# A change to a kernel

A Trainium2 kernel in Tile for eight cores. Each change is traced through the code before it is run; then its result is given, and at the end why.

## The inputs

From the reference program:

~~~python
D_MODEL = 1024
BATCH = 1
SEQ = 1024
DEPTH = 2
GRID_W = 64
CTX_LEN = 256
EPS = 1e-6
Q_BLOCK = 128
ROPE_THETA = 10000.0
F32 = jnp.float32
POOL_WINDOWS = (2, 4, 8, 16)
POOL_GROUP = D_MODEL // 8
POOL_WIDTH = POOL_GROUP * len(POOL_WINDOWS)
DIFF_HEADS = 4
DIFF_HEAD_DIM = 64
DIFF_V_DIM = 2 * DIFF_HEAD_DIM
DIFF_QK_WIDTH = DIFF_HEADS * 2 * DIFF_HEAD_DIM
DIFF_WIDTH = DIFF_HEADS * DIFF_V_DIM
AB_IN_WIDTH = POOL_WIDTH + 2 * DIFF_QK_WIDTH + DIFF_WIDTH
AB_OUT_WIDTH = POOL_WIDTH + DIFF_WIDTH
MLA_HEADS = 16
MLA_NOPE = 64
MLA_ROPE = 32
MLA_QK = MLA_NOPE + MLA_ROPE
MLA_V = 64
MLA_Q_RANK = 384
MLA_KV_RANK = 256
FFN_HIDDEN = -(-(8 * D_MODEL) // (3 * 256)) * 256
N_AB = (DEPTH + 1) // 2
N_MLA = DEPTH // 2
kernel_name = "hybrid_pool_diffattn_mla_prefix_dit"
~~~

The reference program's inputs, by name, type and shape, before any split over the cores:

~~~text
x: bfloat16 [1, 1024, 1024]
c: bfloat16 [1, 1024]
ctx: bfloat16 [1, 256, 1024]
c_ctx: bfloat16 [1024]
mod_w: bfloat16 [2, 1024, 6144]
mod_b: bfloat16 [2, 6144]
norm_mix_g: bfloat16 [2, 1024]
norm_ffn_g: bfloat16 [2, 1024]
ffn_w_gate: bfloat16 [2, 1024, 2816]
ffn_w_up: bfloat16 [2, 1024, 2816]
ffn_w_down: bfloat16 [2, 2816, 1024]
ab_w_in: bfloat16 [1, 1024, 2048]
ab_w_out: bfloat16 [1, 1024, 1024]
pool_w: bfloat16 [1, 4, 128, 128]
pool_scale: bfloat16 [1, 512]
diff_q_norm_g: bfloat16 [1, 64]
diff_k_norm_g: bfloat16 [1, 64]
diff_lam_q1: bfloat16 [1, 64]
diff_lam_k1: bfloat16 [1, 64]
diff_lam_q2: bfloat16 [1, 64]
diff_lam_k2: bfloat16 [1, 64]
diff_subln_g: bfloat16 [1, 128]
mla_w_dq: bfloat16 [1, 1024, 384]
mla_q_lat_g: bfloat16 [1, 384]
mla_w_uq: bfloat16 [1, 384, 1536]
mla_w_dkv: bfloat16 [1, 1024, 288]
mla_kv_lat_g: bfloat16 [1, 256]
mla_w_ukv: bfloat16 [1, 256, 2048]
mla_q_norm_g: bfloat16 [1, 96]
mla_k_norm_g: bfloat16 [1, 96]
mla_w_out: bfloat16 [1, 1024, 1024]
~~~

## The kernel

This version passes the check below. Parts that the changes do not touch are left out, as marked.

~~~python
import numpy as np
import concourse.bass as bass
from concourse import mybir
F32 = mybir.dt.float32
BF = mybir.dt.bfloat16
F16 = mybir.dt.float16
FR = mybir.dt.float32r
AF = mybir.ActivationFunctionType
OP = mybir.AluOpType
AX = mybir.AxisListType
ET = mybir.EngineType
DEBUG = False
DBGN = []
P = 128
EPS = 1e-6
GROUPS = [list(range(8))]
KB = 1024
# ... lines 18 to 48 left out
class Arena:
    def __init__(self, pool, lo, hi):
        self.pool, self.lo, self.hi, self.cur = pool, lo, hi, lo
    def t(self, shape, dt, name, bufs=1):
        n = _SZ[dt]
        for s in shape[1:]:
            n *= s
        n = (n + 31) // 32 * 32
        assert self.cur + n * bufs <= self.hi, (name, self.cur, n * bufs, self.hi)
        off = self.cur
        self.cur += n * bufs
        if bufs == 1:
            return self.pool.tile(shape, dt, name=name, tag=name, offset=off, bufs=1)
        return [self.pool.tile(shape, dt, name=f"{name}_{i}", tag=f"{name}_{i}", offset=off + i * n, bufs=1) for i in range(bufs)]
def kernel(tc, ins, outs):
    nc = tc.nc
    V, A, G, T, SY = nc.vector, nc.scalar, nc.gpsimd, nc.tensor, nc.sync
    out = outs[0]
    def dbg(name, ap):
        if DEBUG:
            d = nc.dram_tensor("dbg_" + name, list(ap.shape), ap.dtype if ap.dtype != FR else F32, kind="Internal")
            G.dma_start(out=d[tuple(slice(None) for _ in ap.shape)], in_=ap if ap.dtype != FR else ap.bitcast(F32))
            DBGN.append("dbg_" + name)
    def bc(ap, axis, n):
        u = ap.unsqueeze(axis)
        s = list(u.shape)
        s[axis] = n
        return u.to_broadcast(s)
    def allgather(pairs):
        with tc.collective(replica_groups=GROUPS, shared_outs=[d for d, _ in pairs], sems=1) as cc:
# ... lines 79 to 81 left out
            cc.wait_inc(rv, 16 * len(pairs), acquire=[d for d, _ in pairs])
    def alltoall(dst, src):
        with tc.collective(replica_groups=GROUPS, shared_outs=[dst], sems=1) as cc:
            (rv,) = cc.sems
            cc.remote_dma_broadcast_einops(dst, src, remote_sem=rv, rearrange="R p S f -> S p R f")
            cc.wait_inc(rv, 16, acquire=[dst])
    def rsqrt(dst, src, scale, tmp):
        A.activation(tmp, src, AF.Ln, bias=epsc[0:src.shape[0], :], scale=scale)
        A.activation(dst, tmp, AF.Exp, scale=-0.5)
# ... lines 91 to 99 left out
    with ExitStack() as es:
        pp = es.enter_context(tc.sbuf_pool(name="pp", bufs=1))
        big = es.enter_context(tc.sbuf_pool(name="big", bufs=1))
        psp = es.enter_context(tc.psum_pool(name="psp", bufs=1))
        def bank(i, shape, dt, name):
            return psp.tile(shape, dt, name=name, tag=f"b{i}", bufs=1)
# ... lines 106 to 108 left out
        ident32 = pp.tile([P, P], F32, name="ident32")
        identb = pp.tile([P, P], BF, name="identb")
        ident16 = pp.tile([P, P], F16, name="ident16")
        onesr = pp.tile([P, P], FR, name="onesr")
        epsc = pp.tile([P, 1], F32, name="epsc")
        rowsA = pp.tile([48, P], BF, name="rowsA")
        rowsB = pp.tile([96, P], BF, name="rowsB")
        SY.dma_start(out=rowsA[0:8, :], in_=ins["c"][0].rearrange("(k p) -> k p", p=P))
        A.dma_start(out=ident32[:], in_=eye_d[:, :])
        A.dma_start(out=rowsA[8:16, :], in_=ins["c_ctx"].rearrange("(k p) -> k p", p=P))
        A.dma_start(out=rowsA[16:32, :], in_=ins["norm_mix_g"].rearrange("l (k p) -> (l k) p", p=P))
        A.dma_start(out=rowsA[32:48, :], in_=ins["norm_ffn_g"].rearrange("l (k p) -> (l k) p", p=P))
        A.dma_start(out=rowsB[:, :], in_=ins["mod_b"].rearrange("l (k p) -> (l k) p", p=P))
        V.memset(onesr[:].bitcast(F32), 1.0)
        V.memset(epsc[:], EPS)
        V.tensor_copy(identb[:], ident32[:])
        V.tensor_copy(ident16[:], ident32[:])
        vecA = pp.tile([P, 48], F32, name="vecA")
        vecB = pp.tile([P, 96], F32, name="vecB")
        mv = pp.tile([P, 8, 4], F16, name="mv")
        modl = [pp.tile([P, 48, 2], F32, name=f"mod{l}") for l in range(2)]
        G1 = [pp.tile([P, 8, 2], F32, name=f"G1_{l}") for l in range(2)]
        G2 = [pp.tile([P, 8, 2], F32, name=f"G2_{l}") for l in range(2)]
        neglam = pp.tile([P, 1], F32, name="neglam")
        sublng = pp.tile([P, 1], F32, name="sublng")
        hT = pp.tile([P, 8, 160], F32, name="hT")
# ... lines 135 to 140 stand in the diff
            return w[:, bass.ds(lo, n)].rearrange("(k p) f -> p k f", p=P)
        l0 = Arena(big, C0, TOP)
        s0 = Arena(big, 0, WD0)
        lw = Arena(big, LW0, C0)
        s0d = Arena(big, LW0, LW0 + 16 * KB)
        s0b = Arena(big, LW0 + 16 * KB, C0)
        s0c = Arena(big, C0 + 48 * KB, TOP)
        grp, half = pid // 2, pid % 2
        w_in = ins["ab_w_in"][0]
        wm0 = s0.t([P, 8, 256], BF, "wm0")
        wraw = s0.t([P, 8, 256], BF, "wraw")
        wgrp = s0.t([P, 8, 128], BF, "wgrp")
        pw = s0.t([P, 64], BF, "pw")
        pws = s0.t([P, 64], BF, "pws")
        pwf = s0.t([P, 64], F16, "pwf")
        grow = s0.t([P, 2, 64], BF, "grow")
        lamt = s0c.t([P, 4, 64], BF, "lamt")
        sgb = s0c.t([P, 1], BF, "sgb")
        rope0 = s0.t([P, 2, 10, 32], F32, "rope0")
# ... lines 160 to 196 left out
        ssq = s0.t([P, 10, 2], F32, "ssq")
        lnq = s0.t([P, 10, 2], F32, "lnq")
# ... lines 199 to 213 left out
        def warm(n, bk, nm, after=None):
            pj = bank(bk, [P, 4, 128], F32, "warm" + nm)
            for i in range(n):
                w_ = T.matmul(pj[:], ident16[:], bc(ident16[:], 1, 4), start=True, stop=True)
                if after is not None and i == 0:
                    dep(w_, after)
# ... lines 220 to 225 left out
        def rope_tab(i, hf):
            sl = slice(hf * 32, hf * 32 + 32)
            so = slice(32 - hf * 32, 64 - hf * 32)
            V.tensor_tensor(tC[:, :, i, sl], rope0[:, 0], bc(growf[:, i, sl], 1, 10), OP.mult)
            G.tensor_tensor(tS[:, :, i, sl], rope0[:, 1], bc((ngrow if hf == 0 else growf)[:, i, so], 1, 10), OP.mult)
        pj_ = {}
        def proj_mm(t, bk, ks):
            if t not in pj_:
                pj_[t] = bank(bk, [P, 512], F32, f"pj{t}")
            for k in ks:
                st_ = aCc[:, k, t * 128:(t + 1) * 128] if t < 2 else aL[k // 4][:, t - 2, k % 4, :]
                T.matmul(pj_[t][:, 0:320], st_, wall[:, k, :], start=(k == 0), stop=(k == 7))
        def proj_ev(t, eng=None):
            if eng is V:
                return V.tensor_copy(PQ[:, t], pj_[t][:, 0:320])
            return A.activation(PQ[:, t], pj_[t][:, 0:320], AF.Copy)
        def rope_a(g, n):
            s = slice(2 * g, 2 * g + 2)
            sq, t1, t2 = sq_[n % 2], t1_[n % 2], t2_[n % 2]
            A.activation(sq[:], PQ[:, s, 0:128], AF.Square)
            src_ = PQ[:, s, 0:128].rearrange("p t (b d) -> p t b d", b=2)
            G.tensor_tensor(t2[:, :, :, 0:32], src_[:, :, :, 32:64], tS[:, s, :, 0:32], OP.mult)
# ... lines 248 to 257 stand in the diff
            s = slice(2 * g, 2 * g + 2)
            G.tensor_copy(VA[:, s, 0:128], PQ[:, s, 192:320])
            G.tensor_copy(UD[:, s], bc(PQ[:, s, 128:192], 2, 2))
        def tr_pair(g, n):
            pt = bank(6 + n % 2, [P, 2, 2, 128], F32, f"ptq{g}")
            for b in range(2):
                for i in range(2):
                    T.transpose(out=pt[0:65, b, i, :], in_=qkn[:, 2 * g + i, b, :], identity=ident32[:])
            A.activation(KT[0:65, g * 256:(g + 1) * 256], pt[0:65, 1].rearrange("p a b -> p (a b)"), AF.Copy)
            if n % 2:
                V.tensor_copy(QT[0:65, g * 256:(g + 1) * 256], pt[0:65, 0].rearrange("p a b -> p (a b)"))
            else:
                A.activation(QT[0:65, g * 256:(g + 1) * 256], pt[0:65, 0].rearrange("p a b -> p (a b)"), AF.Copy)
        with tc.manual_schedule(engines={ET.PE, ET.Activation, ET.DVE, ET.Pool}):
            pA = bank(0, [P, 512], BF, "pA")
            T.transpose(out=pA[:, 0:16], in_=rowsA[0:16, :], identity=identb[0:16, 0:16])
            V.tensor_copy(vecA[:, 0:16], pA[:, 0:16])
            A.activation(sil[:, 0], vecA[:, 0:16], AF.Exp, scale=-1.0)
# ... lines 276 to 290 left out
            rsqrt(sso[:, 2:3], sso[:, 0:1], 1.0 / 1024, sso[:, 1:2])
            A.activation(junk[0:32], co[:], AF.Square, accum_out=ssc[:, 0:1])
            rsqrt(ssc[:, 2:3], ssc[:, 0:1], 1.0 / 1024, ssc[:, 1:2])
# ... lines 294 to 311 left out
            V.tensor_tensor(modl[0][:, 0:16, :].rearrange("p (r h) v -> p r h v", h=2), mr0[:].rearrange("p r (h v) -> p r h v", h=2),
                            bc(vecB[:, 0:16].rearrange("p (r h) -> p r h", h=2), 3, 2), OP.add)
            V.scalar_tensor_tensor(G1[0][:], modl[0][:, 8:16, :], 1.0, bc(vecA[:, 16:24], 2, 2), op0=OP.add, op1=OP.mult)
            V.tensor_tensor(act_[:], ptn2[:], bc(G1[0][:, :, 1], 2, 32), OP.mult)
            V.tensor_tensor(aoC[:], act_[:], bc(modl[0][:, 0:8, 1], 2, 32), OP.add)
# ... lines 317 to 320 left out
            A.activation(wgT[:, 0:4], ptw[:, 0:4], AF.Copy)
            A.activation(wgT[:, 4:8], ptw[:, 4:8], AF.Copy)
# ... lines 323 to 333 left out
            A.activation(wall[:, :, 128:192], pwu[:], AF.Copy)
# ... lines 335 to 342 left out
            ptc = bank(1, [P, 8, 128], BF, "ptco")
            for k in range(8):
                T.transpose(out=ptc[:, k, 0:32], in_=co[:, k * 128:(k + 1) * 128], identity=identb[0:32, 0:32])
            warm(9, 7, "s")
            A.activation(xTo[:, :, 0:128], ptx[:], AF.Copy)
            A.activation(xTo[:, :, 128:160], ptc[:, :, 0:32], AF.Copy)
            G.memset(QT[64:128, :].bitcast(F32), 0.0)
            G.memset(KT[64:128, :].bitcast(F32), 0.0)
            for q in range(2):
                ks = slice(4 * q, 4 * q + 4)
                g_i = V.tensor_copy(aCc[:, ks].rearrange("p k (r f) -> p k r f", r=8), aC[:, :, ks].rearrange("p r k f -> p k r f"))
            for i in range(2):
                for hf in range(2):
                    rope_tab(i, hf)
            for t in range(2):
                proj_mm(t, 6 + t, range(8))
                proj_ev(t)
            rope_a(0, 0)
# ... lines 361 to 381 stand in the diff
        dbg("qkn", qkn[:])
        wdA = Arena(big, WD0, LW0)
        ysend = wdA.t([P, 8, 160], F16, "ysend")
        yrecv = wdA.t([P, 8, 160], F16, "yrecv")
        osend = wdA.t([P, 8, 160], F16, "osend")
        orecv = wdA.t([P, 8, 160], F16, "orecv")
        mix = wdA.t([P, 8, 160], F16, "mix")
        mx_ = wdA.t([P, 4], F32, "mx", bufs=3)
        mn_ = wdA.t([P, 2, 65], F32, "mn", bufs=3)
        rc_ = wdA.t([P, 2], F32, "rc", bufs=2)
        on_ = wdA.t([P, 2, 128], F16, "on", bufs=2)
        PT_ = wdA.t([P, 10, 256], F16, "PT", bufs=2)
        for m_ in mn_:
            G.memset(m_[:, :, 0:64], 0.0)
        wo = lw.t([P, 8, 1024], BF, "wo")
        gate = [g_i]
        def gated(d):
            if gate[0] is not None:
# ... lines 400 to 405 left out
        for i, n_ in enumerate(("diff_lam_q1", "diff_lam_q2", "diff_lam_k1", "diff_lam_k2")):
# ... lines 407 to 410 left out
        wg_t, wu_t = {}, {}
        def load_gu(l, c):
            o = RING0 + (c % NRING) * 8 * KB
            g_ = big.tile([P, 8, 256], BF, name=f"wg{l}_{c}", tag=f"wg{l}_{c}", offset=o, bufs=1)
            u_ = big.tile([P, 8, 256], BF, name=f"wu{l}_{c}", tag=f"wu{l}_{c}", offset=o + 4 * KB, bufs=1)
            gated(SY.dma_start(out=g_[:], in_=ins["ffn_w_gate"][l, :, c * 256:(c + 1) * 256].rearrange("(k p) f -> p k f", p=P)))
            gated(SY.dma_start(out=u_[:], in_=ins["ffn_w_up"][l, :, c * 256:(c + 1) * 256].rearrange("(k p) f -> p k f", p=P)))
            wg_t[l, c], wu_t[l, c] = g_, u_
# ... lines 419 to 422 left out
        wdkv = lw2.t([P, 8, 288], BF, "wdkv")
        wdq = lw2.t([P, 8, 384], BF, "wdq")
        wuq = lw2.t([P, 3, 192], BF, "wuq")
        wukv = lw2.t([P, 2, 256], BF, "wukv")
        st1.update(wdkv=wdkv, wdq=wdq, wuq=wuq, wukv=wukv)
        gated(SY.dma_start(out=wdkv[:], in_=ins["mla_w_dkv"][0].rearrange("(k p) f -> p k f", p=P)))
        gated(SY.dma_start(out=wdq[:], in_=ins["mla_w_dq"][0].rearrange("(k p) f -> p k f", p=P)))
# ... lines 430 to 435 left out
        def pool_tiles(ts):
            py = bank(7, [P, 4, 128], F32, f"py{ts[0]}")
            for i, t in enumerate(ts):
                first, last = t in (0, 2), t in (1, 9)
                c0 = 0 if first else (256 if last else 128)
                T.matmul(py[:, i, :], ud[t], band[:, c0:c0 + 128], start=i == 0, stop=first and last, skip_group_check=True)
                if not first:
                    T.matmul(py[:, i, 0:8], ud[t - 1], band[:, 384:392], start=False, stop=last, skip_group_check=True)
                if not last:
                    T.matmul(py[:, i, 120:128], ud[t + 1], band[:, 392:400], start=False, stop=True, skip_group_check=True)
            if ts[0] == 0:
                A.activation(ysend[:, :, 128:160], py[:, 0:2, :].rearrange("p t (s f) -> p (t s) f", s=4), AF.Copy)
            else:
                A.activation(ysend[:, ts[0] - 2:ts[0] + 2, 0:128], py[:], AF.Copy)
        def mod_blocks():
            pm = bank(7, [P, 5, 4], F32, "pmx")
            for b in range(5):
                mod_mms(pm[:, b], wmx[:, b], 1)
            anch["pool"] = V.tensor_copy(msx[:].rearrange("p (b f) -> p b f", b=5), pm[:])
        def mod_exchange():
            dep(G.tensor_tensor(lamp[:], lamt[:, 0:2], lamt[:, 2:4], OP.mult), anch["pool"])
            V.reduce_sum(lams[:], lamp[:], axis=AX.X)
            A.activation(lams[:], lams[:], AF.Exp)
# ... lines 459 to 468 stand in the diff
            G.tensor_tensor(modl[0][:, 16:48, :], modl[0][:, 16:48, :], bc(vecB[:, 16:48], 2, 2), OP.add)
            G.tensor_tensor(modl[1][:], modl[1][:], bc(vecB[:, 48:96], 2, 2), OP.add)
            V.scalar_tensor_tensor(G2[0][:], modl[0][:, 32:40, :], 1.0, bc(vecA[:, 32:40], 2, 2), op0=OP.add, op1=OP.mult)
            V.scalar_tensor_tensor(G1[1][:], modl[1][:, 8:16, :], 1.0, bc(vecA[:, 24:32], 2, 2), op0=OP.add, op1=OP.mult)
            V.scalar_tensor_tensor(G2[1][:], modl[1][:, 32:40, :], 1.0, bc(vecA[:, 40:48], 2, 2), op0=OP.add, op1=OP.mult)
            V.tensor_copy(sh1[:], modl[1][:, 0:8, :])
            for l in range(2):
                V.tensor_copy(shF[l][:], modl[l][:, 24:32, :])
            V.tensor_copy(msk[:, 0:128], ident32[0:2, 0:1].to_broadcast([2, 128]))
            V.tensor_copy(msk[:, 128:160], ident32[0:2, 1:2].to_broadcast([2, 32]))
        units = [1, 2, 0, 3, 4]
        sncnt = [0]
        stcnt = [0]
        def nk(u):
            return 2 if u == 0 else 10
        def max_pieces(n):
            u = units[n]
            out_ = []
# ... lines 487 to 502 left out
        def max_tr(n):
# ... lines 504 to 507 left out
            A.activation(QT[64:65, u * 256:(u + 1) * 256], pm[64:65].rearrange("p a b -> p (a b)"), AF.Copy)
# ... lines 509 to 516 left out
        def pv_pieces(n):
# ... lines 518 to 524 left out
                    out_.append(f)
            def fin():
                V.reciprocal(rc_[n % 2][:].unsqueeze(2), po[:, :, 128:129])
                V.tensor_tensor(on_[n % 2][:], po[:, :, 0:128], bc(rc_[n % 2][:], 2, 128), OP.mult)
            def tr():
                pt = bank(7, [P, 2, 128], F16, f"pto{n}")
                for qi in range(2):
                    T.transpose(out=pt[:, qi, :], in_=on_[n % 2][:, qi, :], identity=ident16[:])
                if u == 0:
                    A.activation(osend[:, :, 128:160], pt[:].rearrange("p t (s f) -> p (t s) f", s=4), AF.Copy)
                else:
                    A.activation(osend[:, 2 * u - 2:2 * u, 0:128], pt[:], AF.Copy)
            return out_, fin, tr
        pw_ = {}
        def wo_mm(ms, ks):
            for m in ms:
                if m // 3 not in pw_:
                    pw_[m // 3] = bank((6, 5, 7)[m // 3], [P, 3, 160], F32, f"pwo{m // 3}")
            for k in ks:
# ... lines 544 to 573 stand in the diff
        def load_wd(l, b):
            w_ = big.tile([P, 22, 256], BF, name=f"wd{l}_{b}", tag=f"wd{l}_{b}", offset=WD0 + b * 11 * KB, bufs=1)
# ... lines 576 to 582 stand in the diff
            hsq = ar.t([P, 8, NT], FR, f"hsqf{l}")
            hg = ar.t([P, 8, NT], F32, f"hgf{l}")
            hGf = ar.t([P, 8, NT], F16, f"hGf{l}")
            rs = ar.t([P, NT], F32, f"rsf{l}")
# ... lines 587 to 593 stand in the diff
            pgu = {}
            def gu_banks(c):
                pgu[c] = (bank(1 + c % 2, [P, 2, NT], F32, f"pg{l}_{c}"), bank(3 + c % 2, [P, 2, NT], F32, f"pu{l}_{c}"))
            ORD = [0, 3, 6, 1, 4, 7, 2, 5]
            def gu_k(c, k, src, fin):
                for w_, p_ in zip((wg_t[l, c], wu_t[l, c]), pgu[c]):
                    for i in range(2):
                        T.matmul(p_[:, i, :], w_[:, k, i * 128:(i + 1) * 128], src[:, k, :], start=(k == ORD[0] and i == 0), stop=(fin and k == ORD[7]),
                                 skip_group_check=True)
            def first(k):
                if k == ORD[0]:
                    gu_banks(0)
                T.matmul(pss[:, 0:NT], onesr[:], hsq[:, k], start=(k == ORD[0]), stop=(k == ORD[7]))
                gu_k(0, k, hGf, False)
            LAG = 3
            for n, m in enumerate(ORD):
                residual(m)
                A.activation(hsq[:, m], hT[:, m, 0:NT], AF.Square)
                if n % 2:
                    A.activation(hGf[:, m, 0:128], hT[:, m, 0:128], AF.Copy, scale=Gv[:, m, 0:1])
                else:
                    V.tensor_scalar(hGf[:, m, 0:128], hT[:, m, 0:128], Gv[:, m, 0:1], None, op0=OP.mult)
                if NT > 128:
                    G.tensor_scalar(hGf[:, m, 128:NT], hT[:, m, 128:NT], Gv[:, m, 1:2], None, op0=OP.mult)
                if n >= LAG:
# ... lines 619 to 625 stand in the diff
                V.tensor_tensor(st2[:], stf[:], msk[:], OP.mult)
# ... lines 627 to 636 stand in the diff
                    A.activation(fT[:, k, 0:128], hg[:, k, 0:128], AF.Identity, scale=Gv[:, k, 0:1], bias=mod[:, 24 + k, 0:1])
                else:
# ... lines 639 to 654 stand in the diff
                        for w_, p_ in ((wg_t[l, c], g_in), (wu_t[l, c], u_in)):
                            for i in range(2):
                                for k in range(8):
                                    T.matmul(p_[:, i, :], w_[:, k, i * 128:(i + 1) * 128], fT[:, k, :], start=(k == 0), stop=(k == 7))
                if c < 3:
                    load_gu(l, NRING + c)
                elif c < 7 and l == 0:
                    load_wd(l, c - 3)
                sg, gu = sg_[c % 2], gu_[c % 2]
                A.activation(sg[:], g_in[:], AF.Exp, scale=-1.0)
                A.activation(sg[:], sg[:], AF.Ln, bias=1.0)
                A.activation(sg[:], sg[:], AF.Exp, scale=-1.0)
                V.tensor_tensor(gu[:], g_in[:], sg[:], OP.mult)
                V.tensor_tensor(hid[:, 2 * c:2 * c + 2], gu[:], u_in[:], OP.mult)
            after_gu()
            wd = [wd_t[l, b] for b in range(4)]
            for b in range(4):
                pds = [bank(5 + i, [P, NT], F32, f"pd{l}_{b}_{i}") for i in range(2)]
                for i in range(2):
# ... lines 674 to 677 left out
                    if NT > 128:
                        V.scalar_tensor_tensor(hT[:, m, 128:NT], pds[i][:, 128:NT], modl[l][:, 40 + m, 1:2], hT[:, m, 128:NT], op0=OP.mult, op1=OP.add)
                    pre_block(ar, m)
                    if m:
                        after_block(ar, m - 1)
            after_block(ar, 7)
        cA = Arena(big, C0 + 38 * KB, TOP)
        def l1_loads():
# ... lines 686 to 695 left out
            wo1 = st1["wo1"] = big.tile([P, 8, 1024], BF, name="wo1", tag="wo1", offset=LW0, bufs=1)
# ... lines 697 to 712 left out
            for hf in range(2):
                a, o_ = hf * 16, 16 - hf * 16
                sl = slice(a, a + 16)
                G.tensor_tensor(tCq[:, :, sl], rope1[:, 0, 2:10], bc(gf[:, 0, 64 + a:80 + a], 1, 8), OP.mult)
                G.tensor_tensor(tCk[:, :, sl], rope1[:, 0], bc(gf[:, 1, 64 + a:80 + a], 1, 10), OP.mult)
                sg0 = ngf[:, 0, o_:o_ + 16] if hf == 0 else gf[:, 0, 64 + o_:80 + o_]
                sg1 = ngf[:, 1, o_:o_ + 16] if hf == 0 else gf[:, 1, 64 + o_:80 + o_]
                G.tensor_tensor(tSq[:, :, sl], rope1[:, 1, 2:10], bc(sg0, 1, 8), OP.mult)
                G.tensor_tensor(tSk[:, :, sl], rope1[:, 1], bc(sg1, 1, 10), OP.mult)
# ... lines 722 to 727 left out
        def l1_lat():
# ... lines 729 to 741 left out
        def l1_scale(ar, m):
            hG, hsq = st1["hG"], st1["hsq1"][m]
            V.tensor_scalar(hG[:, m, 0:128], hT[:, m, 0:128], G1[1][:, m, 0:1], None, op0=OP.mult)
            V.tensor_scalar(hG[:, m, 128:160], hT[:, m, 128:160], G1[1][:, m, 1:2], None, op0=OP.mult)
            A.activation(hsq[:], hT[:, m], AF.Square)
        def l1_down(ar, m):
            hG, hsq = st1["hG"], st1["hsq1"][m]
            if m == 0:
                l1_down_banks()
            T.matmul(st1["pss"][:, 0:160], onesr[:], hsq[:], start=(m == 0), stop=(m == 7))
            for i in range(2):
                T.matmul(st1["pc"][:, i, :], wdkv[:, m, i * 128:(i + 1) * 128], hG[:, m, :], start=(m == 0 and i == 0), stop=False, skip_group_check=True)
            T.matmul(st1["pkr"][0:32, 0:160], wdkv[:, m, 256:288], hG[:, m, :], start=(m == 0), stop=False, skip_group_check=True)
            for i in range(3):
                T.matmul(st1["pq"][:, i, :], wdq[:, m, i * 128:(i + 1) * 128], hG[:, m, 0:128], start=(m == 0 and i == 0), stop=False, skip_group_check=True)
        def after_attn0():
            ar0 = Arena(big, C0, TOP)
            f0t = ffn_tiles(0, 160, ar0)
            lx = Arena(big, C0 + 20 * KB, TOP)
            oc = lx.t([P, 4, 160], F32, "oc")
            osq = lx.t([P, 4, 160], FR, "osq")
# ... lines 763 to 768 stand in the diff
                A.activation(osq[:, s], oc[:, s], AF.Square)
                pss = bank(3 + g, [P, 512], F32, f"psso{g}")
# ... lines 771 to 802 stand in the diff
                        ptr()
                    for _ in range(len(pv) if last else min(5, len(pv))):
                        pv.pop(0)()
                    if fin and not pv:
                        fin()
                        fin = None
                    for _ in range(2 if n == 0 else 1):
                        if mq:
                            mq.pop(0)()
# ... lines 812 to 818 stand in the diff
                f()
            fin()
            tr()
            alltoall(orecv[:], osend[:])
            after_attn0()
        dbg("h2", hT[:])
        ca = Arena(big, C0, C0 + 26 * KB)
        cb = Arena(big, WD0 + 22 * KB, LW0)
        kv = Arena(big, C0 + 26 * KB, C0 + 38 * KB)
        cq = Arena(big, cA.cur - 7680, TOP)
        lnh = ca.t([P, 160], F32, "lnh")
        std2 = ca.t([2, 160], F16, "std2")
        std_ = ca.t([2, 160], F32, "std_")
        evar = ca.t([P, 160], F32, "evar")
        rsk0 = ca.t([32, 160], F32, "rsk0")
        krown = ca.t([32, 160], F16, "krown")
        cown = ca.t([P, 2, 160], F16, "cown")
        qown = ca.t([P, 3, 128], F16, "qown")
# ... lines 837 to 843 left out
        with tc.manual_schedule(engines={ET.PE}):
# ... lines 845 to 850 left out
            for i in range(2):
                T.matmul(pc[:, i, :], brow[:, i * 128:(i + 1) * 128], std2[:], start=False, stop=True, skip_group_check=True)
            T.matmul(pkr[0:32, 0:160], brow[:, 256:288], std2[:], start=False, stop=True, skip_group_check=True)
            for i in range(3):
                T.matmul(pq[:, i, :], brow[:, 288 + i * 128:416 + i * 128], std2[:, 0:128], start=False, stop=True, skip_group_check=True)
# ... lines 856 to 863 left out
            V.tensor_tensor(cown[:], pc[:], bc(crs[:], 1, 2), OP.mult)
# ... lines 865 to 887 left out
            qo = V.tensor_tensor(qown[:], pq[:], bc(qrs[:], 1, 3), OP.mult)
            warm(6, 6, "j")
# ... lines 890 to 934 left out
        def k_va(g):
            A.activation(VA1[:, 2 * g:2 * g + 2, :, 0:64], pkv[g][:, :, :, 64:128], AF.Copy)
        def k_n(g):
            s = slice(2 * g, 2 * g + 2)
            V.tensor_tensor(KN[:, s, :, 0:64], pkv[g][:, :, :, 0:64], bc(ssk[:, s], 3, 64), OP.mult)
# ... lines 940 to 944 left out
        def k_ev(g, eng):
            dst, src = KT1[0:97, :, g * 256:(g + 1) * 256], ptk[g][0:97].rearrange("p (h t) f -> p h (t f)", h=2)
            if eng is V:
                V.tensor_scalar(dst, src, gcol[:, 0:1], None, op0=OP.mult)
            else:
                A.activation(dst, src, AF.Copy, scale=gcol[:, 0:1])
        qv = qall[:].rearrange("p r (i f) -> p r i f", i=3)
        def q_mm(g, bk):
            pq2 = bank(bk, [P, 2, 256], F32, f"pq2{g}")
# ... lines 954 to 957 left out
        def q_sq(g):
            s = slice(2 * g, 2 * g + 2)
            qs2, qr, qt = qs2_[g % 2], qr_[g % 2], qt_[g % 2]
            A.activation(qr[:], pq4[g][:, :, :, 64:96], AF.Copy)
            qg = A.activation(qs2[:], pq4[g], AF.Square)
            st1.setdefault("qgate", qg)
            G.tensor_tensor(qt[:, 0], qr[:], bc(tCq[:, s], 2, 2), OP.mult)
            G.tensor_tensor(qt[:, 1, :, :, 0:16], qr[:, :, :, 16:32], bc(tSq[:, s, 0:16], 2, 2), OP.mult)
            G.tensor_tensor(qt[:, 1, :, :, 16:32], qr[:, :, :, 0:16], bc(tSq[:, s, 16:32], 2, 2), OP.mult)
            G.tensor_tensor(qt[:, 0], qt[:, 0], qt[:, 1], OP.add)
        def q_red(g):
            s = slice(2 * g, 2 * g + 2)
            V.reduce_sum(ssQ[:, s], qs2_[g % 2][:], axis=AX.X)
            rsqrt(ssQ[:, s], ssQ[:, s], 1.0 / 96, lnQ[:, s])
        def q_n(g):
            s = slice(2 * g, 2 * g + 2)
            V.tensor_tensor(QN[:, s, :, 0:64], pq4[g][:, :, :, 0:64], bc(ssQ[:, s], 3, 64), OP.mult)
            V.tensor_tensor(QN[:, s, :, 64:96], qt_[g % 2][:, 0], bc(ssQ[:, s], 3, 32), OP.mult)
        def q_tr(g):
# ... lines 977 to 980 left out
            A.activation(QT1[0:97, :, g * 256:(g + 1) * 256], pt[0:97].rearrange("p (h t) f -> p h (t f)", h=2), AF.Copy)
# ... lines 982 to 986 left out
        with tc.manual_schedule(engines={ET.PE, ET.Activation, ET.DVE, ET.Pool}):
            warm(9, 4, "k", qo)
            A.activation(krctx[:], krall[:, :, 128:160], AF.Copy)
# ... lines 990 to 999 left out
            warm(5, 6, "l")
            k_sq(1, 0)
            A.activation(krs[:], pk2[:], AF.Square)
            A.activation(krt[:], pk2[:], AF.Copy)
# ... lines 1004 to 1012 left out
            V.tensor_tensor(ssk[:], ssk[:], bc(ssr[:], 2, 2), OP.add)
            q_sq(0)
            rsqrt(ssk[:], ssk[:], 1.0 / 96, lnk[:])
            q_red(0)
            G.tensor_tensor(KN[:, :, 0, 64:96], kr1[:], bc(ssk[:, :, 0], 2, 32), OP.mult)
            k_n(1)
            V.tensor_tensor(KN[:, :, 1, 64:96], kr1[:], bc(ssk[:, :, 1], 2, 32), OP.mult)
# ... lines 1020 to 1025 left out
            for n, g in enumerate(order):
                k_tr(g, n)
                k_ev(g, V if n in (1, 4) else A)
                if n == 2:
                    warm(1, 0, "m")
# ... lines 1031 to 1033 left out
                warm(1, 0, f"n{n}")
# ... lines 1035 to 1071 left out
        def mx_tr(t):
# ... lines 1073 to 1075 left out
            A.activation(QT1[96:97, :, t * 128:(t + 1) * 128], pm[96:97], AF.Copy)
# ... lines 1077 to 1084 left out
        def pv1_pieces(t):
# ... lines 1086 to 1092 left out
            def fin():
                V.reciprocal(rc1[t % 2][:].unsqueeze(2), po[:, :, 64:65])
                for h in range(2):
                    A.activation(on1[t % 2][:, h], po[:, h, 0:64], AF.Copy, scale=rc1[t % 2][:, h:h + 1])
            def tr():
                pt = bank(7, [P, 128], F16, f"p1to{t}")
                T.transpose(out=pt[:], in_=on1[t % 2][:].rearrange("p h d -> p (h d)"), identity=ident16[:])
                A.activation(osend1[:, t, :], pt[:], AF.Copy)
            return out_, fin, tr
        fo = {}
        def finish_block(ar, m):
            gi, h = m // 2, m % 2
            if h == 0:
                fo[gi] = (bank(7 if gi % 2 else 0, [P, 256], F32, f"pfo{gi}"), ar.t([P, 256], BF, f"fo{gi}"), ar.t([P, 8, 256], BF, f"fr{gi}"))
            po, f_, fr = fo[gi]
            hs = slice(h * 128, h * 128 + 128)
            T.transpose(out=po[:, hs], in_=hT[:, m, 0:128], identity=ident32[:])
            if gi == 3:
                A.activation(f_[:, hs], po[:, hs], AF.Copy)
            elif h == 1:
                A.activation(f_[:], po[:], AF.Copy)
            if h == 1:
                allgather([(fr[:], f_[:])])
            if m == 4:
                dep(store(0), stt[4])
            elif h == 1 and m > 1:
                store(gi)
        def store(g):
            return SY.dma_start(out=out[0, :, g * 256:g * 256 + 256].rearrange("(r p) f -> p r f", p=P), in_=fo[g][2][:])
# ... lines 1122 to 1140 stand in the diff
            mx_tr(0)
            prev = ptr = None
            for t in range(8):
                pv, fin, tr = prev if prev else ([], None, None)
                for g in range(5):
                    st1_group(t, g)
                    if (t, g) in ((0, 1), (1, 2), (2, 3)):
# ... lines 1148 to 1153 stand in the diff
                        ptr()
                    for _ in range(min(5, len(pv))):
                        pv.pop(0)()
                    if fin and not pv:
                        fin()
                        fin = None
                    for _ in range(2 if t == 0 else 1):
                        if mq:
                            mq.pop(0)()
                ptr = tr
                prev = pv1_pieces(t)
            pv, fin, tr = prev
            ptr()
            for f in pv:
                f()
            fin()
            tr()
            alltoall(orecv1[:], osend1[:])
            after_attn1()
        dbg("orecv1", orecv1[:])
~~~

## The check

Each version is built for the chip and then run in the instruction-level simulator with its race detector on. The run must end, and the outputs must be finite and agree with the reference within bounds. A version can fail by a data race, a semaphore race, a deadlock, NaN or inf, wrong values, a read of memory that it has not written, or a refusal by the build. The simulator fills memory that was never written with NaN and refuses most reads of bytes that still belong to an earlier tile. Tile gives a tile its slot at its first write; tiles of one tag take their slots in the order in which the code first writes them, while other ready work may be reordered; a deadlock over slots is found when the kernel is built.

## Change 1, to the kernel above

~~~diff
--- before.py
+++ after.py
@@ -135,6 +135,7 @@
         sh1 = pp.tile([P, 8, 2], F16, name="sh1")
         shF = [pp.tile([P, 8, 2], F16, name=f"shF{l}") for l in range(2)]
         brow = pp.tile([2, 672], F16, name="brow")
+        brT = [pp.tile([2, 2, 512], F16, name="brT")]
         msk = pp.tile([2, 160], F32, name="msk")
         lg = pp.tile([5, P], BF, name="lg")
         def wslice(w, lo, n):
@@ -248,10 +249,10 @@
             G.tensor_tensor(t2[:, :, :, 32:64], src_[:, :, :, 0:32], tS[:, s, :, 32:64], OP.mult)
             V.tensor_tensor(t1[:], PQ[:, s, 0:128], tC[:, s].rearrange("p t b d -> p t (b d)"), OP.mult)
             V.reduce_sum(ssq[:, s], sq[:].rearrange("p t (b d) -> p t b d", b=2), axis=AX.X)
-            rsqrt(ssq[:, s], ssq[:, s], 1.0 / 64, lnq[:, s])
         def rope_b(g, n):
             s = slice(2 * g, 2 * g + 2)
             t1, t2 = t1_[n % 2], t2_[n % 2]
+            rsqrt(ssq[:, s], ssq[:, s], 1.0 / 64, lnq[:, s])
             V.tensor_tensor(t1[:], t1[:], t2[:].rearrange("p t b d -> p t (b d)"), OP.add)
             V.tensor_tensor(qkn[:, s, :, 0:64], t1[:].rearrange("p t (b d) -> p t b d", b=2), bc(ssq[:, s], 3, 64), OP.mult)
         def uv(g):
@@ -361,21 +362,16 @@
             for t in range(2, 8):
                 proj_mm(t, t - 2, range(4))
             rope_b(0, 0)
-            for p in range(1, 4):
+            for p in range(1, 5):
                 for t in (2 * p, 2 * p + 1):
-                    proj_mm(t, None, range(4, 8))
+                    proj_mm(t, t % 8, range(4, 8) if p < 4 else range(8))
                     proj_ev(t)
                 rope_a(p, p)
-                tr_pair(p - 1, p - 1)
+                if p > 1:
+                    tr_pair(p - 2, p - 2)
                 rope_b(p, p)
                 uv(p - 1)
-            for t in (8, 9):
-                proj_mm(t, t - 8, range(8))
-                proj_ev(t)
-            rope_a(4, 4)
             tr_pair(3, 3)
-            rope_b(4, 4)
-            uv(3)
             tr_pair(4, 4)
             uv(4)
         dbg("PQ", PQ[:])
@@ -459,10 +455,7 @@
             V.tensor_tensor(neglam[:], lams[:, 1:2], lams[:, 0:1], OP.subtract)
             nl = V.tensor_scalar(neglam[:], neglam[:], -0.2, None, op0=OP.add)
             dep(V.tensor_scalar(sublng[:], sgb[:], 0.8, None, op0=OP.mult), nl)
-            alltoall(yrecv[:], ysend[:])
             allgather([(mrx[:], msx[:])])
-            G.tensor_copy(mix[0:64, 0:4, :], yrecv[0:64, 0:8:2, :])
-            G.tensor_copy(mix[64:128, 0:4, :], yrecv[64:128, 1:8:2, :])
             for b in range(5):
                 dst = modl[0][:, 16 + 16 * b:32 + 16 * b, :] if b < 2 else modl[1][:, 16 * (b - 2):16 * (b - 1), :]
                 G.tensor_copy(dst.rearrange("p (r h) v -> p r (h v)", h=2), mrx[:, :, 4 * b:4 * b + 4])
@@ -544,30 +537,28 @@
                 for m in ms:
                     T.matmul(pw_[m // 3][:, m % 3, :], wo[:, k, m * 128:(m + 1) * 128], mix[:, k, :], start=(k == 0 and m % 3 == 0),
                              stop=(k == 7), skip_group_check=True)
-        fb = {}
-        def ffn_bias(l, br, bk):
+        def row_bias(nm, bk, nv, col, w_, dst, off, n):
+            t = {}
+            def mm(k):
+                if k == 0:
+                    t[0] = bank(bk, [2, 512], F32, nm)
+                T.matmul(t[0][0:nv, 0:n], col[:, k, 0:nv], w_[:, k, :], start=(k == 0), stop=(k == 7))
+                if k == 7:
+                    V.tensor_copy(dst[:, off:off + n], t[0][0:nv, 0:n])
+            return [lambda k=k: mm(k) for k in range(8)]
+        brF = {0: brT[0], 1: brT[0][0:1]}
+        def ffn_bias(l, c, bks):
             nv = 2 if l == 0 else 1
-            pb = bank(bk, [2, 2, 256], F32, f"pfb{l}")
-            for i, w_ in enumerate((wg_t[l, 0], wu_t[l, 0])):
-                for k in range(8):
-                    T.matmul(pb[0:nv, i, :], shF[l][:, k, 0:nv], w_[:, k, :], start=(k == 0), stop=(k == 7))
-            A.activation(br[:], pb[0:nv].rearrange("v a b -> v (a b)"), AF.Copy)
-            fb[l] = br
-        def l1_bias0():
-            pb = bank(2, [2, 512], F32, "pb0")
-            for k in range(8):
-                T.matmul(pb[:, 0:288], sh1[:, k, :], wdkv[:, k, :], start=(k == 0), stop=(k == 7))
-            V.tensor_copy(brow[:, 0:288], pb[:, 0:288])
-        def l1_bias1():
-            pb2 = bank(7, [2, 512], F32, "pb1")
-            for k in range(8):
-                T.matmul(pb2[:, 0:384], sh1[:, k, :], wdq[:, k, :], start=(k == 0), stop=(k == 7))
-            V.tensor_copy(brow[:, 288:672], pb2[:, 0:384])
+            br = brF[l]
+            return [f for i, w_ in enumerate((wg_t[l, c], wu_t[l, c])) for f in
+                    row_bias(f"pfb{l}_{c}_{i}", bks[i], nv, shF[l], w_, br[:, c], i * 256, 256)]
+        def spread(ops, n):
+            for _ in range(min(n, len(ops))):
+                ops.pop(0)()
         def ffn_tiles(l, NT, ar):
             t = {}
             t["fT"] = ar.t([P, 8, NT], F16, f"fT{l}")
             t["hid"] = ar.t([P, 22, NT], F16, f"hid{l}")
-            t["br"] = ar.t([2 if l == 0 else 1, 512], F16, f"br{l}")
             return t
         wd_t = {}
         stt = {}
@@ -576,7 +567,7 @@
             for q in range(2):
                 gated(SY.dma_start(out=w_[:, q * 11:(q + 1) * 11], in_=ins["ffn_w_down"][l, q * 1408:(q + 1) * 1408, b * 256:(b + 1) * 256].rearrange("(k p) f -> p k f", p=P)))
             wd_t[l, b] = w_
-        def ffn(l, NT, ar, tt, residual, filler, started, after_gu, pre_block, after_block):
+        def ffn(l, NT, ar, tt, residual, started, after_gu, pre_block, after_block):
             nv = 2 if NT > 128 else 1
             Gv, mod = G2[l], modl[l]
             fT, hid = tt["fT"], tt["hid"]
@@ -587,7 +578,7 @@
             ln = ar.t([P, NT], F32, f"lnf{l}")
             stf = ar.t([nv, NT], F32, f"stf{l}")
             st2 = ar.t([nv, NT], F16, f"stf2{l}")
-            tgu = [ar.t([P, 2, NT], F32, f"tgu{l}_{i}") for i in range(2)]
+            tgu = [[ar.t([P, 2, NT], F32, f"tgu{l}_{c}_{i}") for i in range(2)] for c in range(2)]
             sg_ = ar.t([P, 2, NT], F32, f"sg{l}", bufs=2)
             gu_ = ar.t([P, 2, NT], F32, f"gu{l}", bufs=2)
             pss = bank(0, [P, 512], F32, f"pssf{l}")
@@ -619,7 +610,9 @@
                     first(ORD[n - LAG])
             for k in ORD[8 - LAG:]:
                 first(k)
-            filler()
+            gu_banks(1)
+            for k in ORD:
+                gu_k(1, k, hGf, False)
             A.activation(ln[:], pss[:, 0:NT], AF.Ln, bias=epsc[:], scale=1.0 / 1024)
             if nv == 2:
                 A.activation(stf[:], ln[0:2, :], AF.Exp, scale=0.5)
@@ -627,10 +620,11 @@
             else:
                 A.activation(st2[:], ln[0:1, :], AF.Exp, scale=0.5)
             A.activation(rs[:], ln[:], AF.Exp, scale=-0.5)
-            for gi in range(2):
-                for i in range(2):
-                    o = gi * 256 + i * 128
-                    T.matmul(pgu[0][gi][:, i, :], fb[l][:, o:o + 128], st2[:], start=False, stop=True, skip_group_check=True)
+            for c in range(2):
+                for gi in range(2):
+                    for i in range(2):
+                        o = gi * 256 + i * 128
+                        T.matmul(pgu[c][gi][:, i, :], brF[l][:, c, o:o + 128], st2[:], start=False, stop=True, skip_group_check=True)
             for n, k in enumerate(ORD):
                 V.tensor_tensor(hg[:, k], hT[:, k, 0:NT], rs[:], OP.mult)
                 if n % 2:
@@ -639,16 +633,18 @@
                     V.tensor_scalar(fT[:, k, 0:128], hg[:, k, 0:128], Gv[:, k, 0:1], mod[:, 24 + k, 0:1], op0=OP.mult, op1=OP.add)
                 if NT > 128:
                     G.tensor_scalar(fT[:, k, 128:NT], hg[:, k, 128:NT], Gv[:, k, 1:2], mod[:, 24 + k, 1:2], op0=OP.mult, op1=OP.add)
-            for i in range(2):
-                V.tensor_tensor(tgu[i][:], pgu[0][i][:], bc(rs[:], 1, 2), OP.mult)
+            for c in range(2):
+                for i in range(2):
+                    V.tensor_tensor(tgu[c][i][:], pgu[c][i][:], bc(rs[:], 1, 2), OP.mult)
             for c in range(NG):
-                if c == 0:
-                    g_in, u_in = tgu
-                    started()
+                if c < 2:
+                    g_in, u_in = tgu[c]
+                    if c == 0:
+                        started()
                 else:
                     gu_banks(c)
                     g_in, u_in = pgu[c]
-                    if c == 1:
+                    if c == 2:
                         for k in ORD:
                             gu_k(c, k, fT, True)
                     else:
@@ -763,6 +759,7 @@
             oln = lx.t([P, 4, 160], F32, "oln")
             ors = lx.t([P, 4, 160], F32, "ors")
             wo_mm(range(8), range(4))
+            spread(bops, 8)
             for g in range(2):
                 s = slice(2 * g, 2 * g + 2)
                 gate[0] = V.scalar_tensor_tensor(oc[:, s], orecv[:, 4 * g + 1:4 * g + 4:2, :], neglam[:, 0:1], orecv[:, 4 * g:4 * g + 3:2, :], op0=OP.mult, op1=OP.add)
@@ -771,32 +768,40 @@
                 T.matmul(pss[:, 0:320], onesr[:], osq[:, s].rearrange("p a b -> p (a b)"), start=True, stop=True)
                 rsqrt(ors[:, s].rearrange("p a b -> p (a b)"), pss[:, 0:320], 1.0 / 128, oln[:, s].rearrange("p a b -> p (a b)"))
                 V.scalar_tensor_tensor(mix[:, 4 + 2 * g:6 + 2 * g, :], oc[:, s], sublng[:, 0:1], ors[:, s], op0=OP.mult, op1=OP.mult)
-            ffn_bias(0, f0t["br"], 1)
+            spread(bops, 99)
+            warm(3, 7, "c")
             def res(m):
                 wo_mm([m], range(4, 8))
                 p_ = pw_[m // 3][:, m % 3, :]
                 V.scalar_tensor_tensor(hT[:, m, 0:128], p_[:, 0:128], modl[0][:, 16 + m, 0:1], xTo[:, m, 0:128], op0=OP.mult, op1=OP.add)
                 V.scalar_tensor_tensor(hT[:, m, 128:160], p_[:, 128:160], modl[0][:, 16 + m, 1:2], xTo[:, m, 128:160], op0=OP.mult, op1=OP.add)
-            ffn(0, 160, ar0, f0t, res, lambda: (l1_bias0(), l1_bias1()), l1_loads, l1_lat, l1_scale, l1_down)
+            ffn(0, 160, ar0, f0t, res, l1_loads, l1_lat, l1_scale, l1_down)
         NU = len(units)
         with tc.manual_schedule(engines={ET.PE, ET.Pool}):
             for f in max_pieces(0):
                 f()
+            mod_blocks()
+            mod_exchange()
             mq = [f for n in range(1, NU) for f in max_pieces(n)]
             for _ in range(2):
                 mq.pop(0)()
             max_tr(0)
             prev = ptr = None
+            bops = []
             for n in range(NU):
                 pv, fin, tr = prev if prev else ([], None, None)
                 ng = nk(units[n]) // 2
                 for g in range(ng):
                     st_group(n, g)
                     last = g == ng - 1
+                    if (n, g) == (3, 2):
+                        bops += ffn_bias(0, 0, (0, 1))
+                        bops += row_bias("pb0", 2, 2, sh1, wdkv, brow, 0, 288)
+                        bops += row_bias("pb1", 0, 2, sh1, wdq, brow, 288, 384)
+                        bops += ffn_bias(0, 1, (1, 2))
+                    spread(bops, 4)
                     if (n, g) in ((0, 1), (0, 3), (1, 0)):
                         pool_tiles({1: (0, 1), 3: (2, 3, 4, 5), 0: (6, 7, 8, 9)}[g])
-                    if (n, g) == (1, 4):
-                        mod_blocks()
                     if g == min(3, ng - 1) and n + 1 < NU:
                         max_tr(n + 1)
                     if g == min(2, ng - 1) and ptr:
@@ -812,7 +817,9 @@
                 ptr = tr
                 prev = pv_pieces(n)
                 if n == 1:
-                    mod_exchange()
+                    alltoall(yrecv[:], ysend[:])
+                    G.tensor_copy(mix[0:64, 0:4, :], yrecv[0:64, 0:8:2, :])
+                    G.tensor_copy(mix[64:128, 0:4, :], yrecv[64:128, 1:8:2, :])
             pv, fin, tr = prev
             ptr()
             for f in pv:
@@ -1122,19 +1129,20 @@
         def after_attn1():
             ar1 = Arena(big, C0 + 4 * KB, TOP)
             f1t = ffn_tiles(1, 128, ar1)
-            ffn_bias(1, f1t["br"], 1)
+            spread(bops1, 99)
             warm(2, 2, "a")
             def res(m):
                 p_ = bank((6, 5, 7)[m // 3], [P, 128], F32, f"pw1{m}")
                 for k in range(8):
                     T.matmul(p_[:], st1["wo1"][:, k, m * 128:(m + 1) * 128], orecv1[:, k, :], start=(k == 0), stop=(k == 7))
                 V.scalar_tensor_tensor(hT[:, m, 0:128], p_[:], modl[1][:, 16 + m, 0:1], hT[:, m, 0:128], op0=OP.mult, op1=OP.add)
-            ffn(1, 128, ar1, f1t, res, lambda: warm(6, 7, "b"), lambda: None, lambda: None, lambda ar, m: None, finish_block)
+            ffn(1, 128, ar1, f1t, res, lambda: None, lambda: None, lambda ar, m: None, finish_block)
         with tc.manual_schedule(engines={ET.PE}):
             for n, f in enumerate(mx_pieces(0)):
                 f()
                 if n == 2:
                     q_rest(1)
+            bops1 = []
             mq = [f for t in range(1, 8) for f in mx_pieces(t)]
             for _ in range(2):
                 mq.pop(0)()
@@ -1148,6 +1156,9 @@
                         q_tr(t + 1)
                     if (t, g) in ((0, 3), (1, 4)):
                         q_rest(t + 2)
+                    if (t, g) == (6, 1):
+                        bops1 += ffn_bias(1, 0, (0, 1)) + ffn_bias(1, 1, (2, 0))
+                    spread(bops1, 2)
                     if g == 3 and t + 1 < 8:
                         mx_tr(t + 1)
                     if g == 2 and ptr:
~~~

### Trace

1. Hunks in the diff's order:
 - `brT` is added in `pp`, [2,2,512] F16.
 - `rsqrt` on `ssq` moves from `rope_a` to `rope_b`.
 - The projection loop becomes `range(1, 5)` with `proj_mm(t, t % 8, ...)`, and `tr_pair` lags by two. Banks 0, 1, 6 and 7 are touched.
 - `mod_exchange` loses the `yrecv` alltoall and its two `mix` copies.
 - `ffn_bias`, `l1_bias0` and `l1_bias1` become lists of single matmuls from `row_bias`, with `brF` and `spread`. The `br` tile leaves `ffn_tiles`.
 - `ffn` drops `filler`. Chunk 1 joins chunk 0 on the unnormalised path, in banks 2 and 4, and `tgu` becomes two pairs.
 - `after_attn0` gains two `spread` calls and `warm(3, 7, "c")`, bank 7.
 - `mod_blocks` and `mod_exchange` move before the unit loop. `bops` starts at (3, 2) in banks 0, 1 and 2. The `yrecv` exchange runs after n == 1.
 - `after_attn1` and the second loop use `bops1` in banks 0, 1, 2 and 0.

2. `brT`: does every element have a writer before the read? `br[:, c]` with offsets 0 and 256 and n=256 covers 512 columns for c=0 and c=1. For l=0, nv=2 fills both rows. For l=1, `brT[0][0:1]` is one row, written with nv=1. The reader `brF[l][:, c, o:o + 128]` has o up to 384. The `spread(..., 99)` calls come before `ffn`, so every writer is issued first. Both matmul operands are F16 in SBUF with K=2 or K=1, against `st2` of [nv, NT]. This closes.

3. Projection loop. Is bank 0 free for t=8? `pj_[2]` takes t-2=0 and `pj_[3]` takes 1. At p=1, t=2 and t=3 finish k 4..7 and `proj_ev` reads them. At p=4, t=8 and t=9 take banks 0 and 1 after those reads, which are earlier in the text. Tiles 2 to 7 already exist, so their `t % 8` argument is unused. At p=2, 3 and 4 `tr_pair` runs for 0, 1 and 2, after `rope_b(0..2)`; then 3 and 4 follow `rope_b(3)` and `rope_b(4)`. `uv` covers 0..3 in the loop and 4 after it. `t1_[n % 2]` is rewritten by `rope_a(2)` after `rope_b(0)` has read it. `ssq` is summed in `rope_a` and becomes its reciprocal root in `rope_b`, before the multiply. This closes.

4. Moved exchanges. Is `ysend` complete before the alltoall at n == 1? `pool_tiles` runs at (0,1) for tiles 0 and 1, at (0,3) for 2..5 and at (1,0) for 6..9. All three precede the end of n=1. The first part writes columns 128:160 and the others write 0:128 of slots 0..3 and 4..7. `mix[:, 0:4]` is read first by `wo_mm(range(8), range(4))` in `after_attn0`, after n=4. `anch["pool"]` is set by `mod_blocks`, just ahead of the `dep` in `mod_exchange`. `shF` and `sh1` are written there, before the bias matmuls at (3, 2). This closes on the printed lines.

5. `bops` counts: 16 + 8 + 8 + 16 = 48. The eight steps (3,2)..(3,4) and (4,0)..(4,4) at four each give 32. The remaining 16 are chunk 1's bias, taken as 8 after `wo_mm` and the rest by `spread(bops, 99)`. Each tile in banks 0, 1 and 2 is held over eight matmuls. The banks used by `st_group` and `max_pieces` are in left-out lines, so whether another tile lands between cannot be settled. The remaining 16 run after the attention, in banks 1 and 2, away from banks 6, 5 and 7 of `pw_`.

6. `ffn` banks. `gu_banks(0)` takes 1 and 3; `gu_banks(1)` takes 2 and 4. Earlier holders are bias tiles in 1 and 2 and `psso0`, `psso1` in 3 and 4, all read before. Chunk 1's group starts at ORD[0] with start for i == 0 only, runs eight k, then gets the bias with start=False. That is the idiom the Trainium skill's PSUM page gives for groups sharing a bank: one clearing matmul first, disjoint columns after. At c=2 `gu_banks(2)` takes 1 and 3 after `tgu[0]` has been formed. This closes.

7. Arena in bytes for l=0: fT 2560, hid 7040, hsq 5120, hg 5120, hGf 2560, rs, ln and stf 640 each, st2 320, tgu 4 × 1280 = 5120, sg 2560, gu 2560, for a total of 34880. `cA` begins at 38 KB = 38912 past C0, so the printed tiles stay below it. Overlap with `lx` at 20480 falls on tiles whose last reads precede `ffn`.

8. `warm(3, 7, "c")`. Who holds bank 7 at that point? The order in `after_attn0` is `wo_mm(range(8), range(4))`, `spread(bops, 8)`, the g loop, `spread(bops, 99)`, `warm`, and then `ffn` with `res`. In `wo_mm`, m=0..2 makes `pwo0` in bank 6, m=3..5 makes `pwo1` in bank 5, and m=6 makes `pwo2` through `bank((6, 5, 7)[m // 3], ...)` in bank 7. The k=0..3 matmuls for m=6 and 7 then write `pwo2`, so it owns the slot of tag `b7`, whose `bufs=1`.

9. When does `pwo2` end? `res(6)` and `res(7)` call `wo_mm([m], range(4, 8))`, which adds k=4..7 into `pw_[2]`, and the vector instructions then read `p_`. ORD is 0, 3, 6, 1, 4, 7, 2, 5, so these are the third and sixth residuals, all inside `ffn`, after `warm`. The slot is released only after every accessor of `pwo2`.

10. What does `warm` need? `pj = bank(bk, [P, 4, 128], F32, "warm" + nm)` asks for tag `b7`, and its first `T.matmul(pj[:], ...)` needs the slot. That matmul waits for `pwo2`'s release. The release waits for the matmuls of `res(6)` and `res(7)`. Those are on the same engine, later in the text, inside `tc.manual_schedule(engines={ET.PE, ET.Pool})`, which fixes the PE order as written; first writes within one tag keep code order as well. The PE cannot pass the warm matmul, so the wait is a cycle. Could the removed code explain bank 7? The old `l1_bias1` used bank 7 too, but as `filler()`, after every `residual(m)` and so after `pwo2`'s last access was issued. The new call precedes them.

11. Remaining places. In `after_attn1`, `warm(2, 2, "a")` uses bank 2, and `pw1` tiles are made later inside `res`, each complete in itself, so no such cycle is there. `bops1` holds 32 operations: from (6,1) there are 4 + 5 steps at two each, giving 18, and the rest go in `spread(bops1, 99)`. The `st1_group` banks are left out, so clashes in 0, 1 and 2 are open.

12. Weighing. The bank 7 cycle is certain on every schedule and is met at build time, when slots are given out. The possible clashes of bias banks with the left-out score banks would end the same way. No printed line supports a race or wrong values ahead of it. The forecast is a slot deadlock between `warmc` and `pwo2`.

Verdict before the run: it deadlocks (chance of passing: 4 in 100).

### Result

The version deadlocked.

~~~text
concourse.bass_interp.DeadlockException: Deadlock detected!
Tile rope1_1447 (needed by I-1448, InstDMACopy from kernel.py::691) is waiting for a slot of tag 'rope1' (without tag= or offset=, a tile's tag is its name) of pool 'big' (bufs=1); live tiles on the bytes of that tag's free slots: xTo_205.
Tile wo1_1449 (needed by I-1450, InstDMACopy from kernel.py::694) is waiting for a slot of tag 'wo1' (without tag= or offset=, a tile's tag is its name) of pool 'big' (bufs=1); live tiles on the bytes of that tag's free slots: wo_598.
Tile wg0_8_1485 (needed by I-1487, InstDMACopy from kernel.py::412) is waiting for a slot of tag 'wg0_8' (without tag= or offset=, a tile's tag is its name) of pool 'big' (bufs=1); live tiles on the bytes of that tag's free slots: wg0_0_612.
Tile wu0_8_1486 (needed by I-1488, InstDMACopy from kernel.py::413) is waiting for a slot of tag 'wu0_8' (without tag= or offset=, a tile's tag is its name) of pool 'big' (bufs=1); live tiles on the bytes of that tag's free slots: wu0_0_613.
Tile wg0_9_1494 (needed by I-1496, InstDMACopy from kernel.py::412) is waiting for a slot of tag 'wg0_9' (without tag= or offset=, a tile's tag is its name) of pool 'big' (bufs=1); live tiles on the bytes of that tag's free slots: wg0_1_616.
Tile wu0_9_1495 (needed by I-1497, InstDMACopy from kernel.py::413) is waiting for a slot of tag 'wu0_9' (without tag= or offset=, a tile's tag is its name) of pool 'big' (bufs=1); live tiles on the bytes of that tag's free slots: wu0_1_617.
Tile wg0_10_1537 (needed by I-1539, InstDMACopy from kernel.py::412) is waiting for a slot of tag 'wg0_10' (without tag= or offset=, a tile's tag is its name) of pool 'big' (bufs=1); live tiles on the bytes of that tag's free slots: wg0_2_620.
Tile wu0_10_1538 (needed by I-1540, InstDMACopy from kernel.py::413) is waiting for a slot of tag 'wu0_10' (without tag= or offset=, a tile's tag is its name) of pool 'big' (bufs=1); live tiles on the bytes of that tag's free slots: wu0_2_621.
[cut]
~~~

## Trying a fix

Steps 8 to 10 found it: `warmc` asks for tag `b7` while `pwo2` holds it. The waits for `xTo_205`, `wo_598` and the `wg0_0_612` ring follow, since `res` and chunk 0 never finish; the PSUM lines are likely cut. `warm` needs a bank without an unfinished group, and bank 0 is one.

~~~diff
--- before.py
+++ after.py
@@ -770,5 +770,5 @@
                 V.scalar_tensor_tensor(mix[:, 4 + 2 * g:6 + 2 * g, :], oc[:, s], sublng[:, 0:1], ors[:, s], op0=OP.mult, op1=OP.mult)
             spread(bops, 99)
-            warm(3, 7, "c")
+            warm(3, 0, "c")
             def res(m):
                 wo_mm([m], range(4, 8))
~~~

Bank 0 last held `pb1`, whose eight matmuls and copy to `brow` come before the sixteen of chunk 1's bias, in banks 1 and 2. `warmc` therefore waits only for earlier work, and `pssf0` takes bank 0 after it. No space is added. The remaining risk is a bias tile left half done across `st_group` or `max_tr`, whose banks are not printed; it is moderate, and the cut message does not exclude it. Chance of passing: 77 in 100.

The patched version passed the check.

The run confirms that moving `warmc` to bank 0 removes the cycle, and it reached no race or wrong value; the patched version was not run on a chip. The patch cures the fault and keeps all three warm matmuls and every other hunk. The risk that the try saw in the unprinted banks of `st_group` and `max_tr` was a guess at left-out lines, and it did not show. That bank 0 last held `pb1` also rests on left-out lines, such as those of `pv_pieces`; the pass shows only that no tile there blocks `warmc`. The run tested no hunk alone.

## Why change 1 failed

The rule comes from the printed code and the checker's slot rule: a one-slot tag cannot change hands while its holder's remaining accesses stand behind the new writer on an engine whose order is fixed, as `manual_schedule(engines={ET.PE, ET.Pool})` fixes PE. Before the change, `l1_bias1` took bank 7 only in `filler()`, after every residual.

On a chip. The build stops while the instructions are being ordered, so no program exists and nothing reaches a chip.

The trace in hindsight. The forecast was right. Steps 8 to 10 decided it: step 8 found the holder of `b7`, step 9 its last uses, step 10 the cycle. The totals hold when recounted: 34880 bytes, 48 and 32 bias operations, 32 and 18 of them placed inside the loops.

Steps 5 and 11 left banks 0, 1 and 2 open because of left-out lines, and step 12 kept those clashes as possible. The patched version keeps all these placements and passed, so in this build no such clash deadlocks.

To carry over. When a new PSUM tile is first written between the two halves of a split accumulation, list which one-slot PSUM tags still have later matmuls on the same fixed-order PE queue, and take a bank outside that list, or write the new tile after those matmuls.
